# A change to a kernel

A Trainium2 kernel in raw Bass. Each change is traced through the code before it is run; then its result is given, and at the end why.

## The inputs

From the reference program:

~~~python
D_MODEL = 2048
BATCH = 1
SEQ = 256
DEPTH = 2
N_HEADS = 32
HEAD_DIM = 64
SWA_KV_HEADS = 4
SWA_WINDOW = 128
Q_BLOCK = 128
NSA_KV_HEADS = 4
CMP_LEN = 32
CMP_STRIDE = 16
CMP_HIDDEN = 512
SEL_LEN = 64
SEL_TOPK = 16
NSA_WINDOW = 512
D_FF = 5632
CONV_WIDTH = 3
RMS_EPS = 1e-6
MASK_VALUE = -1e30
FORCE_VALUE = 1e30
N_MIXERS = 2
N_SWA_LAYERS = (DEPTH + 1) // 2
N_NSA_LAYERS = DEPTH // 2
SWA_IN = N_HEADS * HEAD_DIM + 2 * SWA_KV_HEADS * HEAD_DIM
NSA_IN = N_HEADS * HEAD_DIM + 6 * NSA_KV_HEADS * HEAD_DIM + 3 * N_HEADS
F32 = jnp.float32
kernel_name = 'hybrid_swa_sink_nsa_convffn'
_drawn_inputs = setup_inputs
def setup_inputs(seed: int = 0) -> dict:
    key = jax.random.key(seed)
    ks = iter(jax.random.split(key, 32))
    def rnd(shape, scale):
        return jax.random.normal(next(ks), shape, jnp.float32) * scale
    HD = N_HEADS * HEAD_DIM
    return {
        'x': rnd((BATCH, SEQ, D_MODEL), 1.0),
        'norm_g': 1.0 + rnd((DEPTH, 4, D_MODEL), 0.02),
        'swa_w_in': rnd((N_SWA_LAYERS, D_MODEL, SWA_IN), D_MODEL ** -0.5),
        'swa_b_in': rnd((N_SWA_LAYERS, SWA_IN), 0.02),
        'swa_sinks': rnd((N_SWA_LAYERS, N_HEADS), 0.5),
        'swa_w_o': rnd((N_SWA_LAYERS, HD, D_MODEL), HD ** -0.5),
        'swa_b_o': rnd((N_SWA_LAYERS, D_MODEL), 0.02),
        'nsa_w_in': rnd((N_NSA_LAYERS, D_MODEL, NSA_IN), D_MODEL ** -0.5),
        'nsa_cmp_pe': rnd((N_NSA_LAYERS, 2, CMP_LEN, HEAD_DIM), 0.1),
        'nsa_cmp_w1': rnd((N_NSA_LAYERS, 2, CMP_LEN * HEAD_DIM, CMP_HIDDEN), (CMP_LEN * HEAD_DIM) ** -0.5),
        'nsa_cmp_b1': rnd((N_NSA_LAYERS, 2, CMP_HIDDEN), 0.02),
        'nsa_cmp_w2': rnd((N_NSA_LAYERS, 2, CMP_HIDDEN, HEAD_DIM), CMP_HIDDEN ** -0.5),
        'nsa_cmp_b2': rnd((N_NSA_LAYERS, 2, HEAD_DIM), 0.02),
        'nsa_w_o': rnd((N_NSA_LAYERS, HD, D_MODEL), HD ** -0.5),
        'ffn_w_gate': rnd((DEPTH, D_MODEL, D_FF), D_MODEL ** -0.5),
        'ffn_w_up': rnd((DEPTH, D_MODEL, D_FF), D_MODEL ** -0.5),
        'ffn_conv_w': rnd((DEPTH, CONV_WIDTH, D_FF), CONV_WIDTH ** -0.5),
        'ffn_conv_b': rnd((DEPTH, D_FF), 0.02),
        'ffn_w_down': rnd((DEPTH, D_FF, D_MODEL), D_FF ** -0.5),
    }
def setup_inputs(seed=0):
    import zlib
    import numpy as np
    out = dict(_drawn_inputs(seed))
    spreads = {}
    factors = {'nsa_cmp_b1': 6.862, 'nsa_cmp_b2': 4.131, 'ffn_conv_b': 3.557}
    for name, (base, spread) in spreads.items():
        noise = np.random.default_rng([zlib.crc32(name.encode()), seed]).standard_normal(out[name].shape)
        drawn = base * np.exp(spread * noise) if base else spread * noise
        out[name] = jnp.asarray(drawn.astype(out[name].dtype))
    for name, factor in factors.items():
        out[name] = (out[name] * factor).astype(out[name].dtype)
    return out
~~~

## The kernel

This version passes the check below. Parts that the changes do not touch are left out, as marked.

~~~python
from contextlib import ExitStack
import numpy as np
import concourse.bass as bass
from concourse import mybir
F32 = mybir.dt.float32
F32R = mybir.dt.float32r
ALU = mybir.AluOpType
ACT = mybir.ActivationFunctionType
P = 128
S = 256
D = 2048
F = 5632
HD = 64
NH = 32
GROUPS = 4
HPG = NH // GROUPS
KT = D // P
FT = F // P
UNIT = 512
UT = UNIT // P
NF = F // UNIT
CK = 2
# ... lines 23 to 36 left out
KV0, Q0, O0, FF0, DN0 = 0, 1, 5, 9, 31
KC1, KS1, KW1, WK1, WV1, Q1, O1, FF1, DN1 = 35, 36, 37, 38, 39, 40, 44, 48, 70
# ... lines 39 to 44 left out
X_BANKS = 3
BLOCKS = 16
LAG = 2
FIRST_SLOT = 3
COMPRESSED, COMPRESSED_TURNED = -1, -2
LAST_SLOT = 47
PAIR_ORDER = [(0, c) for c in range(5)] + [(1, 0), (0, 5)] + [(1, c) for c in range(1, 6)] + [(0, 6), (0, 7), (1, 6), (1, 7)]
PARTS = [(0, 0), (0, 1), (1, 0), (1, 1)]
HELD = 3
# ... lines 54 to 59 stand in the diff
def first_chunk(u):
    longer = min(max(u - DN0, 0), 4) + min(max(u - DN1, 0), 4)
    return CH * u + (CHF - CH) * longer
CHUNKS = first_chunk(UNITS)
MIXED_AT = first_chunk(KS1)
def used_up(u, c=CH - 1):
    return MIXED_AT + MIXED.index((u, c)) + 1
def freed_by(u, c=CH - 1):
    return MIXED.index((u, c)) + RING
def end_of(u):
    return first_chunk(u) + 14 if u in (O0, O1) else first_chunk(u + 1)
# ... lines 71 to 131 left out
def build_program(nc, x, gains, stream, b_in, b_o, sinks, conv, pe, b1, w2, b2k, b2v, w_gates, out):
    with ExitStack() as ctx:
# ... lines 134 to 137 left out
        sets = [ctx.enter_context(nc.psum_tensor(f"set{i}", [P, UT, 512], F32)) for i in range(2)]
# ... lines 139 to 141 left out
        norm_banks = [sets[0], sets[1], sets[0], sets[1], sets[1]]
# ... lines 143 to 177 left out
        with ExitStack() as c:
            hs = sb("hs", [KT, 2 * S], F32R, c)
# ... lines 180 to 256 left out
        hi_ready, lo_ready, chunk_used = sem("hi_ready"), sem("lo_ready"), sem("chunk_used")
        raw_first, hi_first, lo_first = sem("raw_first"), sem("hi_first"), sem("lo_first")
        h_hi_first, h_first = sem("h_hi_first"), sem("h_first")
        half_ready, evacuated = sem("half_ready"), sem("evacuated")
# ... lines 261 to 269 left out
        x_ready, x_turned, h_hi_ready, h_ready = sem("x_ready"), sem("x_turned"), sem("h_hi_ready"), sem("h_ready")
# ... lines 271 to 278 left out
        total_ready, recip_ready, probs_ready = sem("total_ready"), sem("recip_ready"), sem("probs_ready")
# ... lines 280 to 296 left out
        stacked = sem("stacked")
        summed, ffn_scaled = sem("summed"), sem("ffn_scaled")
        passed_dve, passed_pool = sem("passed_dve"), sem("passed_pool")
        out_ready, out_done = sem("out_ready"), sem("out_done")
        diag_part = sem("diag_part")
        N_CONST = 9
        def items_before(layer, g=0):
            return (0 if layer == 0 else GROUPS * HPG) + g * len(attention_items(layer))
# ... lines 305 to 314 stand in the diff
            return c + 1 if n == 0 else CH + (CH - CK) * (n - 1) + c - CK + 1
        def x_count(n, c):
            return (CH - CK) * (n - 1) + c - CK + 1
        def group_pair(layer, m):
            return divmod(m, len(attention_pairs(layer)))
        def pair_heads(layer, m):
            return attention_pairs(layer)[group_pair(layer, m)[1]]
        def pair_item(layer, m):
            return attention_items(layer)[pair_heads(layer, m)[0]]
        def item(layer, m, h):
            g, n = group_pair(layer, m)
# ... lines 326 to 328 left out
        def scaled_item(layer, m, h):
            g, n = group_pair(layer, m)
            return item(layer, m, h) if layer == 0 else item(layer, m, h) - (g + 1)
# ... lines 332 to 343 left out
        def set_of(u):
            if u in (KV0, KC1):
# ... lines 346 to 348 left out
            base = next(b for b in (DN1, FF1, O1, DN0, FF0, O0) if u >= b)
# ... lines 350 to 408 left out
        def _(pool):
# ... lines 410 to 477 left out
            def stack_pair(g, p):
                pool.wait_ge(turned_low, g + 1)
                if g > 0:
                    pool.wait_ge(o_ready, items_through(1, block_pairs(4 * (g - 1) + p)[1]))
                own = slice(p * PAIR_ROWS, (p + 1) * PAIR_ROWS)
                for k, part in enumerate((0, 1, 0)):
                    nc.gpsimd.tensor_copy(stack_c[k * PAIR_ROWS:(k + 1) * PAIR_ROWS, p, :],
                                          turned_c[own, part, :]).then_inc(stacked, 1)
                    pool.wait_ge(stacked, 3 * (UT * g + p) + k + 1)
            for layer in range(2):
                if layer == 1:
                    pool.wait_ge(chunk_used, first_chunk(KC1))
                    nc.gpsimd.memset(blocks[0][:, :, :, GROUPS * NC:HD].bitcast(F32), 0.0).then_inc(pads_ready, 1)
# ... lines 491 to 496 stand in the diff
                    pool.wait_ge(vc_rep_ready, 1)
                    mask_values()
                def normalize(m):
                    i, kind = pair_item(layer, m)
                    g = group_pair(layer, m)[0]
                    if kind == "cmp":
                        return
                    b, n = block_of(layer, m)
# ... lines 505 to 507 left out
                    for h, s in enumerate(pair_heads(layer, m)):
                        i, kind = attention_items(layer)[s]
                        if kind == "swa":
# ... lines 511 to 514 left out
                            nc.gpsimd.tensor_scalar(e[:, P:S], e[:, P:S], recip[:, n, h, 1:2], 1.0, ALU.mult,
                                                    ALU.mult).then_inc(probs_ready, 1)
# ... lines 517 to 522 left out
                        ins.then_inc(probs_ready, 1)
# ... lines 524 to 529 left out
                def next_bias(m):
                    g = group_pair(layer, m)[0]
                    if g == GROUPS - 1:
                        return
                    for h, s in enumerate(pair_heads(layer, m)):
                        i, kind = attention_items(layer)[s]
                        if kind == "sel":
                            continue
                        pool.wait_ge(scores_read, item(layer, m, h) + 1)
                        pool.sem_inc(passed_pool, 1)
# ... lines 540 to 554 stand in the diff
                ff = FF0 if layer == 0 else FF1
                pool.wait_ge(chunk_used, first_chunk(ff))
                nc.gpsimd.tensor_copy(cw[:].rearrange("p a b -> p (a b)"), conv_sb[:, layer, 0, :]).then_inc(cw_ready, 1)
                with pool.Fori(1, NF) as f:
                    pool.wait_ge(conv_step, f * 3 + layer * 3 * NF)
                    nc.gpsimd.tensor_copy(cw[:].rearrange("p a b -> p (a b)"),
                                          conv_sb[:, layer, f, :]).then_inc(cw_ready, 1)
        @block.tensor
        def _(pe):
            mm = nc.tensor.matmul
            def chunk(c, last_c, g, slot, u, rhs, width, kt0, at, tile_before=None, spread=0):
                w = width
                for j in range(CK):
                    first, final = c == 0 and j == 0, c == last_c and j == CK - 1
                    r = rhs(kt0 + j)
                    def high(t):
                        cols = slice(j * UNIT + t * P, j * UNIT + (t + 1) * P)
                        return mm(sets[set_of(u)][:, t, 0:2 * w], whi[:, slot, cols], r, start=first, stop=final)
# ... lines 573 to 579 stand in the diff
                        for t in range(UT):
                            high(t)
                        pe.wait_ge(*((lo_first, 1) if c == 0 else (lo_ready, g + 1)))
                        for t in range(UT):
                            low(t)
                        if c == 0:
                            pe.wait_ge(h_ready, 1)
                            pe.wait_ge(lo_ready, 1)
                        continue
                    for t in range(UT + 1):
# ... lines 590 to 598 left out
                        if final:
                            if t < UT:
                                low(t)
                            if t > 0:
                                last = high(t - 1)
                        else:
                            if t < UT:
                                high(t)
                            if t > 0:
                                last = low(t - 1)
                last.then_inc(chunk_used, 1)
# ... lines 610 to 622 left out
            def token_chunk(u, k, source, c, g, tile_before=None):
# ... lines 624 to 644 left out
                ins.then_inc(chunk_used, 1)
# ... lines 646 to 653 left out
            def last_chunks(u, k, source, n, between):
                for t in range(TT):
                    for c in range(n - HELD, n):
# ... lines 657 to 671 left out
                        if t == 1:
                            ins.then_inc(chunk_used, 1)
# ... lines 674 to 680 left out
            def turn_x(n, c):
                if n == 0:
                    pe.wait_ge(x_in[c], 16)
                    if c >= X_BANKS:
                        pe.wait_ge(x_copied, c - X_BANKS + 1)
                else:
                    pe.wait_ge(x_ready, x_count(n, c))
                if n == 4 and c >= UT:
                    pe.wait_ge(out_ready, c - UT + 1)
                for kt in range(CK):
                    for t in range(TT):
                        if n == 0:
                            o = norm_banks[n][:, c % X_BANKS, t * S + kt * P:t * S + (kt + 1) * P]
                            src = xT[:, c * CK + kt, t * P:(t + 1) * P]
                        else:
                            o = norm_banks[n][:, c % UT if n == 4 else turn_bank(c), kt * S + t * P:kt * S + (t + 1) * P]
                            src = x_sb[:, c, t, kt * P:(kt + 1) * P]
                        ins = nc.tensor.transpose(o, src, ident[:])
                ins.then_inc(x_turned, 1)
            def turn_part(n, c, t):
                pe.wait_ge(x_part, 4 * (n - 1) + CK * t + c + 1)
                for kt in range(CK):
                    ins = nc.tensor.transpose(turned_part(n, c, kt, t), x_sb[:, c, t, kt * P:(kt + 1) * P],
                                              ident[:])
                ins.then_inc(x_part_turned, 1)
            def between_norm(n):
                def between(t, c, j):
                    if (t, c, j) == (1, -1, 0):
                        turn_part(n, 0, 0)
                    if (t, c, j) == (1, -1, 1 if n == 1 else 0):
                        turn_part(n, 1, 0)
# ... lines 712 to 722 left out
            def first_chunks(n, u):
# ... lines 724 to 729 left out
                def high(c, j, tile, t):
                    return mm(tokens(sets[set_of(u)][:, tile, :], t), whi[:, (g + c) % RING, cols(j, tile)],
                              tokens(hs[:, CK * c + j, :], t), start=(c, j, t) == (0, 0, 0), stop=False)
                def high_both(c, j, tile):
                    return mm(sets[set_of(u)][:, tile, :], whi[:, (g + c) % RING, cols(j, tile)], hs[:, CK * c + j, :],
                              start=False, stop=False)
                def low(c, j, tile):
                    return mm(sets[set_of(u)][:, tile, S:2 * S], wlo[:, (g + c) % RING, cols(j, tile)], hs[:, CK * c + j, 0:S],
                              start=False, stop=False)
                def first_tokens(tiles):
                    for c, j in early:
                        pe.wait_ge(h_part, part_count(n, c, j, 0))
                        pe.wait_ge(hi_ready, g + c + 1)
                        for tile in tiles:
                            if (c, j) == (0, 0) and set_of(u) == 0 and tile != 1:
                                pe.wait_ge(evacuated, UT * (u - 1) + (CK * (tile - 1) if tile else 0))
                            high(c, j, tile, 0)
                first_tokens((0, 1, 2))
# ... lines 748 to 761 stand in the diff
                        last = low(0, j, tile)
                last.then_inc(chunk_used, 1)
                turn_x(n, CK)
                for j in range(CK):
                    pe.wait_ge(h_part, part_count(n, 1, j, 1))
                    for tile in range(UT):
                        if (1, j) in early:
                            high(1, j, tile, 1)
# ... lines 770 to 775 left out
                last.then_inc(chunk_used, 1)
# ... lines 777 to 779 left out
            def spread_r(n):
                if n == 0:
                    pe.wait_ge(post_in, 32)
                    nc.tensor.transpose(norm_banks[0][0:5 * KT, UT - 1, S:S + P], post_sb[:].rearrange("p a b -> p (a b)"),
                                        ident[:])
                pe.wait_ge(diag_ready, n + 1)
                mm(norm_banks[n][:, UT - 1, 0:S], ones[:], diag[:].rearrange("p a b -> p (a b)"), start=True,
                   stop=True).then_inc(r_spread, 1)
            def q_chunk(u, c, g, banks, tile_before=None):
                slot = g % RING
                for j in range(CK):
                    kt = CK * c + j
                    r = hs[:, kt, :]
# ... lines 793 to 816 left out
                ins.then_inc(chunk_used, 1)
# ... lines 818 to 824 left out
            def attention(layer, host):
# ... lines 826 to 831 left out
                def scores(m, n):
                    i, kind = pair_item(layer, m)
                    g = group_pair(layer, m)[0]
# ... lines 835 to 861 left out
                def turn(m, h):
# ... lines 863 to 865 left out
                    if pair_item(layer, m)[1] == "cmp":
                        pe.wait_ge(cmp_probs, group_pair(layer, m)[0] + 1)
# ... lines 868 to 870 left out
                    else:
                        pe.wait_ge(probs_ready, scaled_item(layer, m, h) + 1)
# ... lines 873 to 877 left out
                def outputs(m, n):
                    i, kind = pair_item(layer, m)
                    g = group_pair(layer, m)[0]
# ... lines 881 to 914 left out
                def blocks_before(tile):
                    for b, k in scoring[tile]:
# ... lines 917 to 920 left out
                        if b < BLOCKS and k in (0, 2):
                            pairs = block_pairs(b)
                            last_group = group_pair(layer, pairs[0])[0] == GROUPS - 1
                            if last_group or k == 0:
                                scores(pairs[k // 2], k // 2)
                            if k == 0 and not last_group:
# ... lines 927 to 942 left out
            def compress_chunk(u, c, g):
                n = u - WK1
                if c == 0:
                    pe.wait_ge(block_ready, n + 1)
                    pe.wait_ge(pads_ready, n + 1)
                    pe.wait_ge(evacuated, UT * (KC1 + 1))
# ... lines 949 to 955 left out
                ins.then_inc(chunk_used, 1)
# ... lines 957 to 963 left out
            def gate_products(c):
                o = sets[1][0:96, 1, :]
                if c == 0:
                    pe.wait_ge(wg_ready, 1)
                    pe.wait_ge(evacuated, UT * (KC1 + 1))
                for kt in (CK * c, CK * c + 1):
                    mm(o, wg_split[:, kt, 0, :], hs[:, kt, :], start=kt == 0, stop=False)
                    ins = mm(o[:, S:2 * S], wg_split[:, kt, 1, :], hs[:, kt, 0:S], start=False, stop=kt == KT - 1)
# ... lines 972 to 1028 left out
            for layer in range(2):
                q0, o0, ff, dn = ((Q0, O0, FF0, DN0), (Q1, O1, FF1, DN1))[layer]
                n = 2 * layer
                if layer == 0:
# ... lines 1033 to 1036 left out
                    unit(KV0, hs, waits=h_waits(n))
                else:
                    first_chunks(n, KC1)
                    unit(KC1, hs, waits=h_waits(n), done=CK)
# ... lines 1041 to 1058 left out
                unit(ff, hs, waits=h_waits(n), done=CK)
                spread_r(n)
                unit(ff + 1, hs, spread=n)
                with pe.Fori(0, NF - 1) as f:
                    for u in (ff + 2, ff + 3):
                        unit(u, hs, lp=(f, 2 * CH, 2 * UT))
# ... lines 1065 to 1090 left out
        def _(act):
            A = nc.scalar.activation
            def split(g0, more=0, turn=0):
                slot = g0 % RING
                act.wait_ge(raw_in[slot], turn + 16 * (g0 // RING + 1))
                if g0 >= RING:
                    act.wait_ge(chunk_used, more + (g0 - RING + 1))
                A(whi[:, slot, :], raw[:, slot, :], ACT.Copy).then_inc(hi_ready, 1)
            def loop_terms(lp):
                return (lp[0] * lp[1], lp[0] * (lp[1] // RING * 16), lp[0] * lp[2]) if lp else (0, 0, 0)
            def unit_first_half(u, lp=None, bias_of=None, scale=1.0, width=S, by_tile=False):
                more, _, more_e = loop_terms(lp)
                act.wait_ge(chunk_used, more + (first_chunk(u) + CH))
                st = set_of(u)
                if bias_of is None:
                    if scale == 1.0 and not by_tile:
                        A(half[:, st, :, 0:width], sets[st][:, :, 0:width], ACT.Copy).then_inc(half_ready, UT)
                    else:
                        for t in range(UT):
                            A(half[:, st, t, :], sets[st][:, t, 0:S], ACT.Copy, scale=scale).then_inc(half_ready, 1)
                else:
                    for t in range(UT):
                        A(half[:, st, t, :], sets[st][:, t, 0:S], ACT.Identity, bias=bias_of(t),
# ... lines 1114 to 1126 left out
            def load_sqrt():
                A(spare[:], eps[:], ACT.Sqrt)
            def take_root(k):
                act.wait_ge(total_sq, k + 1)
                A(root[:], sq_total[:], ACT.Sqrt, bias=eps[:], scale=1.0 / D).then_inc(root_ready, 1)
            def square_x(n, q):
                if n > 0 and q == 0:
                    act.wait_ge(x_part, 4 * n)
                elif n > 0:
                    act.wait_ge(x_ready, x_count(n, CK * q + 1))
                else:
                    act.wait_ge(x_copied, CK * (q + 1))
                for t in range(TT):
                    if q > 0:
                        act.wait_ge(x_squared, 8 * n + 2 * (q - 1) + t + 1)
                    elif n > 0:
                        act.wait_ge(y_squared, 8 * n - 1 + t)
                    A(unread[:, t, :].rearrange("p (a f) -> p a f", a=CK), x_sb[:, q * CK:(q + 1) * CK, t, :], ACT.Square,
                      accum_out=sq_x[:, t, q:q + 1]).then_inc(x_squared, 1)
            def high_of_part(n, gain, c, kt, t):
                k = CK * c + kt
                if kt == 0:
                    act.wait_ge(x_part_turned, 4 * (n - 1) + CK * t + c + 1)
                A(hs[:, k, t * P:(t + 1) * P], turned_part(n, c, kt, t), ACT.Copy,
                  scale=g_sb[:, gain, k:k + 1]).then_inc(h_hi_part, 1)
            def high_of_h(n, gain, c):
                act.wait_ge(x_turned, rest_count(n, c))
                for kt in range(CK):
                    ins = A(hs[:, c * CK + kt, 0:S], norm_banks[n][:, turn_bank(c), kt * S:(kt + 1) * S], ACT.Copy,
                            scale=g_sb[:, gain, c * CK + kt:c * CK + kt + 1])
                ins.then_inc(h_hi_ready, 1)
            def high_of_x(c):
                act.wait_ge(x_in[c], 16)
                for kt in range(CK):
                    k = c * CK + kt
                    ins = A(hs[:, k, 0:S], xT[:, k, :], ACT.Copy, scale=g_sb[:, 0, k:k + 1])
                    if k == 0:
                        ins.then_inc(h_hi_first, 1)
                ins.then_inc(h_hi_ready, 1)
            def bias_kv(which):
                act.wait_ge(summed, which + 1)
                t = (k_raw, v_raw)[which]
                for f in range(2):
                    b = 16 + 2 * which + f
                    A(t[:, 0, f, :], t[:, 0, f, :], ACT.Identity, bias=b_in_sb[:, b:b + 1]).then_inc(kv_biased, 1)
            def split_first():
                for j in range(CK):
                    act.wait_ge((raw_first, raw_in[0])[j], 16)
                    A(whi[:, 0, j * UNIT:(j + 1) * UNIT], raw[:, 0, j * UNIT:(j + 1) * UNIT],
                      ACT.Copy).then_inc((hi_first, hi_ready)[j], 1)
            def first_norm():
# ... lines 1178 to 1181 left out
                for c in range(CH):
# ... lines 1183 to 1187 left out
                    if c in (4, 6):
                        square_x(0, c // 2 - 2)
                split(first_chunk(Q0))
                square_x(0, 2)
                split(first_chunk(Q0) + 1)
                square_x(0, 3)
                take_root(0)
                split(first_chunk(Q0) + 2)
                unit_first_half(KV0)
# ... lines 1197 to 1201 left out
            def prenorm(n, gain, u):
                g0 = first_chunk(u)
                split(g0 + 1)
                for c, kt in PARTS[:3]:
                    high_of_part(n, gain, c, kt, 0)
                if n > 1:
                    high_of_part(n, gain, 1, 1, 0)
                y_evac(u - 1, n - 1, 3, (1,))()
                if n == 1:
                    act.wait_ge(h_part, part_count(n, 1, 0, 0))
                    high_of_part(n, gain, 1, 1, 0)
                for c, kt in PARTS:
                    high_of_part(n, gain, c, kt, 1)
                split(g0 + 2)
                for c in range(CK, CH):
# ... lines 1217 to 1226 stand in the diff
                    for t in tiles:
                        act.wait_ge(y_first if t == 0 else chunk_used, 4 * n + k + 1 if t == 0 else end_of(u))
                        src = sets[0][:, CK * (k % 2) + t, :]
                        if biased:
                            act.wait_ge(evacuated, UT * u + CK * (t + 1))
                            src = y[:, CK * k:CK * (k + 1), t, :]
                        if k > 0:
                            act.wait_ge(y_squared, 8 * n + 2 * (k - 1) + t + 1)
# ... lines 1235 to 1237 left out
                        A(dst, src, ACT.Square, accum_out=sq_y[:, t, k:k + 1]).then_inc(y_squared, 1)
                        if k == 3:
                            act.wait_ge(y_squared, 8 * n + 7 + t)
                            act.wait_ge(y_part_ready, n + 1)
                            A(root[:, t:t + 1], sq_y[:, t, 3:4], ACT.Sqrt, bias=y_part[:, t:t + 1],
                              scale=1.0 / D).then_inc(y_root, 1)
                return evac
            def attention(layer, host):
# ... lines 1246 to 1249 left out
                def copy_turned(m, h):
                    act.wait_ge(probs_turned, item(layer, m, h) + 1)
                    if pair_item(layer, m)[1] == "cmp":
                        if m > 0:
                            act.wait_ge(stacked, 3 * UT * group_pair(layer, m)[0])
                        A(scored_c[:], ps_turned[:, 0:S], ACT.Copy)
                        A(turned_c[:, 0, :], ps_turned[:, 0:S], ACT.Copy).then_inc(turned_copied, 1)
# ... lines 1257 to 1263 left out
                    A(turned[:, n, h, 0:wide], ps_turned[:, 0:wide], ACT.Copy).then_inc(turned_copied, 1)
                def copy_scores(m):
                    g = group_pair(layer, m)[0]
# ... lines 1267 to 1269 left out
                    A(scored_c[:], ps_scores[0][1][:, 0:S], ACT.Copy).then_inc(cmp_copied, 1)
                def exponents(m, h):
                    g, n = group_pair(layer, m)
                    i, kind = attention_items(layer)[attention_pairs(layer)[n][h]]
                    if kind == "cmp":
                        act.wait_ge(cmp_step, g * 6 + 3)
                        A(probs_c[:], probs_c[:], ACT.Exp, scale=-1.0).then_inc(exp_ready, 1)
# ... lines 1277 to 1280 left out
                    for t in range(TT):
                        cols = slice(ends[t], ends[t + 1])
                        ins = A(probs[:, pair_block % 2, b, h, cols], scored[:, b, h, cols], ACT.Exp, bias=neg_max[:, b, h, t:t + 1],
                                scale=-1.0, accum_out=sums[:, b, h, t:t + 1])
                    if kind == "swa":
                        ins = A(sink_e[:, b, h, :], neg_max[:, b, h, :], ACT.Exp,
                                bias=sinks_sb[:, g * HPG + i:g * HPG + i + 1])
                    ins.then_inc(exp_ready, 1)
                def pair_high(m):
                    g = group_pair(layer, m)[0]
                    p = pair_item(layer, m)[0] // 2
                    act.wait_ge(o_ready, items_through(layer, m))
                    A(os_[:, g * 4 + p, 0:S], ps_o[:, 0:S], ACT.Copy).then_inc(o_hi_ready, 1)
                def twin_high(m):
                    act.wait_ge(o_ready, items_through(layer, m + 1))
                    A(os_[:, m:m + 2, 0:S], ps_o[:].rearrange("p (a s) -> p a s", a=2), ACT.Copy).then_inc(o_hi_ready, 2)
# ... lines 1297 to 1339 left out
            for layer in range(2):
                q0, o0, ff, dn = ((Q0, O0, FF0, DN0), (Q1, O1, FF1, DN1))[layer]
                if layer == 0:
                    first_norm()
                else:
                    prenorm(2, 4, KC1)
                    def kc_evac():
# ... lines 1347 to 1350 left out
                        unit_first_half(KC1)
                    unit(KC1, kc_evac, done=CH)
                def block_high(n):
                    act.wait_ge(block_built, n + 1)
                    A(blocks[n][:, :, 0, 0:GROUPS * NC], block_f[:], ACT.Copy).then_inc(block_hi, 1)
                def gate_weights_high():
                    act.wait_ge(late_in, 64)
                    A(wg_split[:, :, 0, :], wg_raw[:], ACT.Copy).then_inc(wg_hi, 1)
                def copy_z(n):
                    act.wait_ge(chunk_used, used_up(WK1 + n))
# ... lines 1361 to 1364 left out
                    A(z_sb[:], sets[1][:, 3 * n, :], ACT.Copy).then_inc(z_ready, 1)
                def copy_gates():
                    act.wait_ge(gate_dot, 1)
                    A(gate_t[0:96, :], sets[1][0:96, 1, 0:S], ACT.Copy).then_inc(gate_half, 1)
                def hidden_units():
                    act.wait_ge(z_folded, 2)
                    for n in range(2):
                        for t in range(UT):
                            at_t = n * S + t * HD
                            ins = A(cmp_h[:, n, t, :], sets[1][:, 2, at_t:at_t + GROUPS * NC],
                                    ACT.Gelu_apprx_tanh, bias=b1_sb[:, n, t:t + 1])
                    ins.then_inc(cmp_h_ready, 1)
                def copy_values():
                    for w in range(2):
                        act.wait_ge(v_turned, 2 + w)
                        A(v_nat[:, w].rearrange("p a b -> p (a b)"), sets[1][:, 1 - w, :], ACT.Copy).then_inc(v_ready, 1)
                def after_values():
                    if layer == 0:
                        act.wait_ge(v_turned, 1)
                        A(v_nat[:, 0].rearrange("p a b -> p (a b)"), sets[1][:, 0, :], ACT.Copy).then_inc(v_ready, 1)
# ... lines 1385 to 1387 left out
                    A(gates[:].rearrange("p a b -> p (a b)"), ps_turned[:, S:S + TT * 96], ACT.Exp,
                      scale=-1.0).then_inc(gate_exp, 1)
                    act.wait_ge(cmp_made, 1)
                    for par in range(2):
                        hp = slice(par * HD, (par + 1) * HD)
                        ins = A(kc_all[hp].rearrange("p (g a n) -> p g a n", g=GROUPS, a=2)[:, :, par, 0:NC],
# ... lines 1394 to 1397 left out
                    A(vc_all[0:GROUPS * NC, :], ps_o[0:GROUPS * NC, 0:HD], ACT.Copy).then_inc(vc_ready, 1)
                def q_bias(u):
                    if layer == 1:
                        return
                    for t in range(UT):
                        act.wait_ge(prepared, 2)
                        act.wait_ge(q_scaled, UT * (u - Q0) + t + 1)
                        A(qg[:, t, :], qg[:, t, :], ACT.Identity,
                          bias=b_q[:, UT * (u - Q0) + t:UT * (u - Q0) + t + 1]).then_inc(evacuated, 1)
                def copy_repeated():
                    act.wait_ge(vc_rep_done, 1)
                    A(vc_rep[:, 0, :], sets[1][:, 0, 0:GROUPS * HD], ACT.Copy).then_inc(vc_rep_hi, 1)
# ... lines 1410 to 1445 left out
                act.wait_ge(chunk_used, first_chunk(o0))
# ... lines 1447 to 1455 left out
                def ffn_pair(ff, lp, f, first=False):
# ... lines 1457 to 1462 left out
                    A(gate[:], gate[:], ACT.Silu).then_inc(gate_ready, 1)
# ... lines 1464 to 1468 left out
                    A(hid[:, bass.ds(f * UT, UT), 0:S], gate[:], ACT.Copy).then_inc(hid_hi, 1)
# ... lines 1470 to 1472 left out
                act.wait_ge(chunk_used, first_chunk(dn))
# ... lines 1474 to 1477 left out
            for c in range(CH):
                act.wait_ge(x_turned, rest_count(4, c + CK))
                for part in [slice(0, CK)] if c < CH - 1 else [slice(0, 1), slice(1, 2)]:
                    A(out_f[:, c * CK + part.start:c * CK + part.stop, :],
                      norm_banks[4][:, c % UT, part.start * S:part.stop * S].rearrange("p (a s) -> p a s", s=S),
                      ACT.Copy).then_inc(out_ready, 1)
        @block.vector
        def _(dve):
            V = nc.vector
            def split(g0, more=0):
                slot = g0 % RING
                dve.wait_ge(hi_ready, more + (g0 + 1))
                V.tensor_tensor(wlo[:, slot, :], raw[:, slot, :], whi[:, slot, :].bitcast(F32),
                                ALU.subtract).then_inc(lo_ready, 1)
# ... lines 1492 to 1532 left out
                V.reciprocal(r_token[:, t:t + 1], root[:, t:t + 1]).then_inc(y_inverse, 1)
                dve.wait_ge(y_inverse, TT * n + t + 1)
            def low_of_part(n, gain, c, kt, t):
                k = CK * c + kt
                dve.wait_ge(h_hi_part, part_count(n, c, kt if (n, c, t) == (1, 1, 0) or (c, t) == (0, 1) else 1, t))
                V.scalar_tensor_tensor(hs[:, k, S + t * P:S + (t + 1) * P], turned_part(n, c, kt, t),
                                       g_sb[:, gain, k:k + 1], hs[:, k, t * P:(t + 1) * P].bitcast(F32),
                                       ALU.mult, ALU.subtract).then_inc(h_part, 1)
            def low_of_h(n, gain, c):
                dve.wait_ge(h_hi_ready, rest_count(n, c))
                for kt in range(CK):
                    k = c * CK + kt
                    ins = V.scalar_tensor_tensor(hs[:, k, S:2 * S], norm_banks[n][:, turn_bank(c), kt * S:(kt + 1) * S],
                                                 g_sb[:, gain, k:k + 1], hs[:, k, 0:S].bitcast(F32),
                                                 ALU.mult, ALU.subtract)
                ins.then_inc(h_ready, 1)
            def make_diag():
                for t in range(TT):
                    ins = V.tensor_scalar(diag[:, t, :], ident[:], r_token[:, t:t + 1], None, ALU.mult)
                ins.then_inc(diag_ready, 1)
            def low_of_x(c):
                for kt in range(CK):
                    k = c * CK + kt
                    dve.wait_ge(*((h_hi_first, 1) if k == 0 else (h_hi_ready, c + 1)))
                    ins = V.scalar_tensor_tensor(hs[:, k, S:2 * S], xT[:, k, :], g_sb[:, 0, k:k + 1],
                                                 hs[:, k, 0:S].bitcast(F32), ALU.mult, ALU.subtract)
# ... lines 1559 to 1561 left out
            def copy_x(c):
                dve.wait_ge(x_turned, c + 1)
                V.tensor_copy(x_sb[:, c].rearrange("p t f -> p (t f)"), norm_banks[0][:, c % X_BANKS, :]).then_inc(x_copied, 1)
# ... lines 1565 to 1570 left out
            def first_norm():
# ... lines 1572 to 1587 left out
                add_halves(KV0, lambda t: (k_raw if t < 2 else v_raw)[:, 0, t % 2, :])
                split(first_chunk(Q0) + RING - 1)
            def after_q0_split(c):
                if c == RING:
                    spread_to_rnorm(0)
                if c == RING + 1:
                    times_r(KV0, k_raw[:, 0], 1)
                if c == RING + 2:
                    times_r(KV0, v_raw[:, 0], 2)
# ... lines 1597 to 1608 left out
            def bias_y(u, n, k, t):
                bias_row = bo_rows[:, k * UNIT:(k + 1) * UNIT].rearrange("p (a f) -> p a f", a=CK)
                dve.wait_ge(y_first if t == 0 else chunk_used, 4 * n + k + 1 if t == 0 else end_of(u))
# ... lines 1612 to 1614 left out
            def scale_y(u, n, k, t):
                cols = slice(k * UNIT, (k + 1) * UNIT)
                gain = gain_rows[:, cols].rearrange("p (a f) -> p a f", a=CK)
                part = y[:, CK * k:CK * (k + 1), t, :]
                dve.wait_ge(y_squared, 8 * n + 2 * k + t + 1)
                if O0 <= u < O0 + 4:
                    V.tensor_tensor(part, part, gain, ALU.mult).then_inc(y_scaled, 1)
                    return
                V.tensor_tensor(part, sets[0][:, CK * (k % 2) + t, :].rearrange("p (a f) -> p a f", a=CK), gain,
                                ALU.mult).then_inc(evacuated, CK)
            def y_evac(u, n, k):
                def evac():
# ... lines 1627 to 1635 left out
                    for t in range(TT if k < 3 else 1):
                        scale_y(u, n, k, t)
# ... lines 1638 to 1640 left out
            def add_y(lo, hi, done, by, tiles=(0, 1)):
                for t in tiles:
                    ins = V.scalar_tensor_tensor(x_sb[:, lo:hi, t, :], y[:, lo:hi, t, :], r_token[:, t:t + 1],
                                                 x_sb[:, lo:hi, t, :], ALU.mult, ALU.add)
                if done is not None:
                    ins.then_inc(done, by)
            def last_norm(n, u_last):
                dve.wait_ge(evacuated, UT * u_last + CK)
# ... lines 1649 to 1653 left out
                ins.then_inc(x_ready, 1)
                for c in range(3, CH):
                    add_y(c, c + 1, x_ready, 1)
                    if c == 4:
                        scale_y(u_last, n, 3, 1)
                        dve.wait_ge(evacuated, UT * (u_last + 1))
            def norms(n, u_last, gain, u):
                g0 = first_chunk(u)
                biased = n == 0
                if biased:
                    bias_y(u_last, n, 3, 0)
                    dve.wait_ge(y_scaled, 6)
                else:
                    dve.wait_ge(evacuated, UT * u_last)
                inverse_of_y(n, 0)
                for c in range(CK):
                    add_y(c, c + 1, x_part, 1, (0,))
                scale_y(u_last, n, 3, 0)
                add_y(2, 4, None, 0, (0,))
                for c, kt in PARTS[:2]:
                    low_of_part(n + 1, gain, c, kt, 0)
                if biased:
# ... lines 1676 to 1704 stand in the diff
                low_of_h(n + 1, gain, 5)
                split(g0 + 5)
# ... lines 1707 to 1717 stand in the diff
                    V.tensor_copy(post_rows[0:5 * KT, :], norm_banks[0][0:5 * KT, UT - 1, S:S + P]).then_inc(rows_turned, 1)
                V.tensor_copy(rnorm[:], norm_banks[n][:, UT - 1, 0:S]).then_inc(rnorm_ready, 1)
                dve.wait_ge(rnorm_ready, n + 1)
            def times_r(u, t, k):
                dve.wait_ge(evacuated, UT * (u + 1))
                V.tensor_tensor(t, t, row_of_r(t.shape[1]), ALU.mult).then_inc(summed, 1)
                dve.wait_ge(summed, k)
            def attention(layer, host):
# ... lines 1726 to 1729 left out
                def add_bias(m, h):
                    g, n = group_pair(layer, m)
# ... lines 1732 to 1758 left out
                def reciprocals(m):
                    g = group_pair(layer, m)[0]
# ... lines 1761 to 1776 left out
                    if layer == 1 and pair_block > 0:
                        dve.wait_ge(probs_ready, scaled_item(layer, block_pairs(pair_block - 1)[b], -1) + 1)
                    if layer == 0 and m >= 2:
                        dve.wait_ge(probs_ready, scaled_item(layer, m - 2, -1) + 1)
# ... lines 1781 to 1791 left out
                def pair_low(m):
                    g = group_pair(layer, m)[0]
# ... lines 1794 to 1832 left out
            def attention_unit(u, evac, step):
                g0 = first_chunk(u)
                for tile in range(CH * UT):
                    step(tile)
                    if u < KC1 and tile == CH * UT - 2:
# ... lines 1838 to 1840 left out
                if u > KC1:
# ... lines 1842 to 1871 left out
            for layer in range(2):
                q0, o0, ff, dn = ((Q0, O0, FF0, DN0), (Q1, O1, FF1, DN1))[layer]
                if layer == 0:
                    first_norm()
                else:
                    def kc_evac():
                        spread_to_rnorm(2)
                        add_halves(KC1, lambda t: kc_raw[:, t // 2, t % 2, :])
                    unit(KC1, kc_evac, done=CH)
                    times_r(KC1, kc_raw[:].rearrange("p a b s -> p (a b) s"), 3)
# ... lines 1882 to 1890 left out
                def read_kv(n):
                    dve.wait_ge(chunk_used, used_up((KS1, KW1)[n]))
# ... lines 1893 to 1911 left out
                def q_evac(u, halves=(0, 1)):
                    g = u - q0
                    for half_unit in halves:
                        if half_unit == 0:
                            dve.wait_ge(q_first, GROUPS * layer + g + 1)
                        else:
                            dve.wait_ge(chunk_used, first_chunk(u) + CH)
# ... lines 1919 to 2009 left out
                if layer == 0:
                    norms(n + 1, dn + 3, 4, KC1)
# ... lines 2012 to 2025 left out
    for layer in range(2):
# ... lines 2027 to 2061 left out
~~~

## The check

Each version is built for the chip and then run in the instruction-level simulator with its race detector on. The run must end, and the outputs must be finite and agree with the reference within bounds. A version can fail by a data race, a semaphore race, a deadlock, NaN or inf, wrong values, a read of memory that it has not written, or a refusal by the build. The simulator fills memory that was never written with NaN and refuses most reads of bytes that still belong to an earlier tile.

## Change 1, to the kernel above

~~~diff
--- before.py
+++ after.py
@@ -54,6 +54,8 @@
 PAIR_ROWS = 2 * NP
 STACK_ROWS = 3 * PAIR_ROWS
 STACK_AFTER = {3: (0,), 5: (1,), 7: (2, 3)}
+LAST_STACK_BEFORE = {3: (0,), 5: (1,), 7: (2,)}
+LAST_STACK_AFTER = {7: (3,)}
 BLOCK_SPLITS = (8, 10, 12, 14)
 FIRST_PRODUCTS = 10
 OUT_PARTS = [(0, 4, 2), (4, 8, 4), (8, 12, 6), (12, 14, 7), (14, 15, 8), (15, 16, 9)]
@@ -305,10 +307,10 @@
         def bias_before(layer):
             return 0 if layer == 0 else HPG + 3 * HPG
         def turned_part(n, c, kt, t):
-            b = c if t == 0 or c == 1 else (2, 0)[kt]
+            b = c if t == 0 else (2, 0)[kt] if c == 0 else 3 if n == 1 else 1
             return norm_banks[n][:, b, t * S + kt * P:t * S + (kt + 1) * P]
         def turn_bank(c):
-            return 3 if c == CK else (c + 1) % CK
+            return 2 if c == CK else (c + 1) % CK
         def part_count(n, c, kt, t):
             return 8 * (n - 1) + 4 * t + CK * c + kt + 1
         def rest_count(n, c):
@@ -491,6 +493,8 @@
                     nc.gpsimd.memset(blocks[1][:, :, :, GROUPS * NC:HD].bitcast(F32), 0.0).then_inc(pads_ready, 1)
                 else:
                     pool.wait_ge(chunk_used, 2)
+                if layer == 1:
+                    pool.wait_ge(chunk_used, end_of(KC1))
                 bias_tables(layer)
                 if layer == 1:
                     pool.wait_ge(gates_ready, 1)
@@ -540,15 +544,21 @@
                         t = bias_c[:].rearrange("p a b n -> p (a b n)") if kind == "cmp" else bias[:, i, :]
                         nc.gpsimd.tensor_scalar(t, t, 0.25, 1.0, ALU.mult, ALU.mult).then_inc(bias_ready, 1)
                 for m in range(PAIRS[layer]):
+                    g, r = group_pair(layer, m)
+                    last_group = layer == 1 and g == GROUPS - 1
+                    if last_group and r in LAST_STACK_BEFORE:
+                        pool.wait_ge(probs_ready, scaled_item(layer, m - 1, -1) + 1)
+                        for p in LAST_STACK_BEFORE[r]:
+                            stack_pair(g, p)
                     normalize(m)
                     next_bias(m)
                     if layer == 0 and m > 0:
                         mask_turned(m - 1)
                     if layer == 1:
-                        g, r = group_pair(layer, m)
-                        if r in STACK_AFTER:
+                        after = LAST_STACK_AFTER if last_group else STACK_AFTER
+                        if r in after:
                             pool.wait_ge(probs_ready, scaled_item(layer, m, -1) + 1)
-                        for p in STACK_AFTER.get(r, ()):
+                        for p in after.get(r, ()):
                             stack_pair(g, p)
                 if layer == 0:
                     mask_turned(PAIRS[0] - 1)
@@ -573,7 +583,7 @@
                     def low(t):
                         cols = slice(j * UNIT + t * P, j * UNIT + (t + 1) * P)
                         return mm(sets[set_of(u)][:, t, w:2 * w], wlo[:, slot, cols], r[:, 0:w], start=False, stop=False)
-                    if u == KV0 and j == 0 and c < last_c:
+                    if (u == KV0 and j == 0 and c < last_c) or (u in (FF0, KC1, FF1) and j == 0 and c in (2, 3)):
                         if c == 0:
                             pe.wait_ge(h_first, 1)
                         pe.wait_ge(*((hi_first, 1) if c == 0 else (hi_ready, g + 1)))
@@ -748,14 +758,15 @@
                 if n < 3:
                     first_tokens((3,))
                 turn_part(n, 0, 1)
+                turn_part(n, 1, 1)
                 for j in range(CK):
                     pe.wait_ge(h_part, part_count(n, 0, j, 1))
-                    for tile in range(UT):
-                        if n == 3 and (j, tile) == (0, 3):
-                            first_tokens((3,))
+                    for tile in range(UT if n < 3 else UT - 1):
                         high(0, j, tile, 1)
-                    if j == 0:
-                        turn_part(n, 1, 1)
+                if n == 3:
+                    first_tokens((3,))
+                    for j in range(CK):
+                        high(0, j, 3, 1)
                 pe.wait_ge(lo_ready, g + 1)
                 for j in range(CK):
                     for tile in range(UT):
@@ -1217,10 +1228,9 @@
                     high_of_h(n, gain, c)
                     if c <= 6:
                         split(g0 + c + 1)
-                    if c <= 5:
-                        square_x(n, c - 2)
-                    if c == 6:
-                        take_root(n)
+                    if 3 <= c <= 6:
+                        square_x(n, c - 3)
+                take_root(n)
             def y_evac(u, n, k, tiles=(0, 1)):
                 biased = O0 <= u < O0 + 4
                 def evac():
@@ -1676,29 +1686,30 @@
                     bias_y(u_last, n, 3, 1)
                 for c, kt in PARTS[2:3] if biased else PARTS[2:]:
                     low_of_part(n + 1, gain, c, kt, 0)
+                add_y(4, 6, None, 0, (0,))
                 inverse_of_y(n, 1)
                 for c in range(CK):
                     add_y(c, c + 1, x_part, 1, (1,))
                 if biased:
                     low_of_part(n + 1, gain, 1, 1, 0)
-                scale_y(u_last, n, 3, 1)
                 for c, kt in PARTS[:2]:
                     low_of_part(n + 1, gain, c, kt, 1)
                 add_y(2, 3, x_ready, 1, (1,))
+                scale_y(u_last, n, 3, 1)
                 for c, kt in PARTS[2:]:
                     low_of_part(n + 1, gain, c, kt, 1)
                 split(g0 + 1)
-                low_of_h(n + 1, gain, 2)
                 if biased:
                     dve.wait_ge(y_scaled, 8)
                 else:
                     dve.wait_ge(evacuated, UT * (u_last + 1))
                 add_y(3, 4, x_ready, 1, (1,))
+                low_of_h(n + 1, gain, 2)
                 split(g0 + 2)
+                add_y(4, 5, x_ready, 1, (1,))
                 low_of_h(n + 1, gain, 3)
-                add_y(4, 5, x_ready, 1)
                 split(g0 + 3)
-                add_y(5, 6, x_ready, 1)
+                add_y(5, 6, x_ready, 1, (1,))
                 low_of_h(n + 1, gain, 4)
                 split(g0 + 4)
                 add_y(6, 7, x_ready, 1)
@@ -1707,11 +1718,11 @@
                 add_y(7, 8, x_ready, 1)
                 low_of_h(n + 1, gain, 6)
                 split(g0 + 6)
+                split(g0 + 7)
+                low_of_h(n + 1, gain, 7)
                 token_sum(sq_x, x_squared, 8 * (n + 2))
-                split(g0 + 7)
                 token_inverse(n + 1)
                 make_diag()
-                low_of_h(n + 1, gain, 7)
             def spread_to_rnorm(n):
                 dve.wait_ge(r_spread, n + 1)
                 if n == 0:
~~~

### Trace

1. Hunks in order.
   - Constants: `LAST_STACK_BEFORE`, `LAST_STACK_AFTER`.
   - `turned_part`: part (c=1, t=1) goes to bank 3 for n=1, else bank 1. `turn_bank(2)` goes from 3 to 2.
   - Pool: an extra `chunk_used >= end_of(KC1)` before `bias_tables(1)`.
   - Pool: for the last group, stacking moves ahead of `normalize` at r=3, 5, 7; p=3 stays after r=7.
   - PE `chunk`: the split high/low path also serves FF0, KC1, FF1 at j=0, c=2 and 3.
   - PE `first_chunks`: `turn_part(n, 1, 1)` moves before the t=1 waits; for n=3 tile 3 moves behind tiles 0 to 2.
   - ACT `prenorm`: `square_x` runs one chunk later, `take_root` after the loop.
   - DVE `norms`: `add_y`, `scale_y`, `low_of_h` and the last split reordered; `add_y` for chunks 4 and 5 cut by token tile.

2. Bank map from `norm_banks`: n=1 and 3 use sets[1], n=2 uses sets[0]. Parts with t=0 lie in banks 0 and 1, columns 0:256. Part (0, t=1) has kt=0 in bank 2 (256:384) and kt=1 in bank 0 (384:512). Part (1, t=1) is in bank 3 or 1, columns 256:512. Rest chunks c=2..7 use banks 2,0,1,0,1,0.

3. Does the earlier `turn_part(n, 1, 1)` write bank 1 while ACT or DVE still read part (1, t=0) there? The Trainium skill's PSUM page says two engines on one bank and quadrant collide even at different columns. For n=2 and 3, `turn_part` waits `x_part >= 4(n-1)+4`. In `norms`, that increment comes from `add_y(1, 2, x_part, 1, (1,))`, issued after `low_of_part` for `PARTS[2:]`, t=0. Those lows waited for the ACT highs. VectorE is a strict FIFO queue, and `inverse_of_y(n, 1)` with its own wait lies between. The bank 1 readers are finished. For n=1 the low of (1, kt=1, t=0) comes after that `x_part`, so bank 1 would collide; there the code picks bank 3.

4. Bank 3 of sets[1] at n=1: FF0's products go elsewhere, since the norm holds sets[1] and the O0 tiles are read from `sets[0]`. The earlier version put `turn_x(1, 2)` in the same bank shortly afterwards. Attention's last PSUM readers feed `os_`, which the O0 products consume before this point; the bank declarations are left out. The later `spread_r(1)` write to bank 3 waits `diag_ready`, which DVE gives after every `low_of_part`.

5. Does `turn_x(n, 2)` overwrite part (0, kt=0, t=1) in bank 2? PE first waits `h_part` for (0, j, 1), j=0 and 1, and `x_ready` for chunk 2, given by `add_y(2, 3, x_ready, 1, (1,))` after both lows. Readers are done. For n=2, bank 2 of sets[0] also held y unit 3, t=0; `scale_y(u_last, n, 3, 0)` comes before the t=0 lows on DVE, so it is clear too. Bank 3 held y t=1, whose `scale_y` now runs later, but no n=2 transposition writes bank 3 any more.

6. The alternating banks under the new DVE order:
   - c=3, bank 0: `add_y(3, 4)` follows the low of (0, 1, 1).
   - c=4, bank 1: `add_y(4, 5, ..., (1,))` now precedes `low_of_h(3)`, but bank 1's last readers are the c=1 parts, all earlier.
   - c=5, bank 0: `add_y(5, 6)` comes after `low_of_h(3)`.
   - c=6, bank 1: after `low_of_h(4)`.
   - c=7, bank 0: after `low_of_h(5)`.

   Each reuse has its reader ahead of the `x_ready` step.

7. Values of x. `add_y(4, 6, None, 0, (0,))` reads y chunks 4 and 5, unit k=2. The opening wait (`y_scaled >= 6`, or `evacuated >= UT*u_last`) covers k=0 to 2 on both tiles. r_token tile 0 is ready from `inverse_of_y(n, 0)`. The later calls add only t=1, so no chunk is added twice. `x_ready` still steps chunk 2,3,4,5,6,7, matching `x_count`. Chunks 6 and 7 need k=3, t=1; the `y_scaled >= 8` or `evacuated >= UT*(u_last+1)` wait still precedes them, after the moved `scale_y`.

8. Deadlock around n=3, tile 3? PE's `first_tokens((3,))` needs `evacuated` from `scale_y(.., 3, 1)`. DVE reaches it after the lows of (0, ·, 1), whose transpositions PE has already issued. Its `y_squared` comes from `y_evac(u - 1, n - 1, 3, (1,))`, ahead of the t=1 highs on ACT. The lows of (1, ·, 1) need `turn_part(n, 1, 1)`, also issued already. Tile 3's start matmul still precedes its t=1 products, so the accumulation is right.

9. ACT and DVE tail: c=3..6 give q=0..3. At c=6, `square_x(n, 3)` waits chunk 7 of `x_ready`, which DVE gives after `low_of_h(5)`; high 5 is already done. DVE then runs `low_of_h(6)`, splits 6 and 7, and `low_of_h(7)`, needing highs 6, 7 and `hi_ready` of g0+7, all before `take_root` on ACT. `token_sum` then feeds `take_root`, and `token_inverse` follows. No cycle.

10. PSUM collisions between ACT and DVE on the moved part: `low_of_part` for (c, t)=(1, 1) waits for kt=1's high, so ACT has left the bank. For (0, 1) kt=0 and kt=1 lie in different banks.

11. `chunk` at c=2, 3: j=0 waits `hi_ready >= g+1`, four highs, `lo_ready >= g+1`, four lows, then `continue`. `first` and `final` are False; j=1 sets `last`, so `chunk_used` steps once. FF0, KC1 and FF1 are called with `done=CK` and no `tile_before` or `spread`, so the skipped path drops no such hook. Where `waits` is called is left out.

12. Pool's `end_of(KC1)`: both `pads_ready` memsets precede it in layer 1, and KC1's products use the stream, ACT and DVE. No printed KC1 wait leads back to the bias tables. The semaphore only grows.

13. Last-group stacking. `stacked` is still counted p=0,1,2,3, so 3*(12+p)+k+1 holds. `o_ready` targets blocks 8, 9, 10, two or more behind the pairs being normalized, so PE need not have pair r first. The remaining question is whether `turned_low >= 4` can arrive before pair r=3 is normalized. It depends on the compressed pair at the group's start, which `normalize` skips; the PE schedule that places its transposition is left out, and no printed line puts it behind r=3. The `probs_ready` wait is on Pool's own earlier increments. `next_bias` returns at once for the last group.

14. Forecast: no certain fault appears. The riskiest new access is the bank 1 transposition of step 3, closed by the `x_part` wait; the residual doubt is the unseen PE order of step 13. The version is expected to pass.

Verdict before the run: it passes the check (chance of passing: 80 in 100).

### Result

The version passed the check.

## Why change 1 passed

A near version failed with a data race:

~~~text
PsumBankConflict: PSUM bank conflict (core 0): PE WRITE(set0) and the earlier DVE READ(set0) both use PSUM bank 3, partitions 0-31, and nothing orders them: the earlier instruction is DVE instruction #910 and engine PE is only synchronized with DVE instructions through #909.
Prior Instruction I-13395 : DVE TensorTensor out=[dt.float32@y_set+3328:[[4096, 128], [512, 2], [1, 256]]] in=[dt.float32@set0_set+1536:[[2048, 128], [1, 512]], dt.float32@gain_rows_set+1536:[[2048, 128], [1, 512]]] op=AluOpType.mult  update:S[evacuated]+=2
[cut]
~~~

From that version to this one:

~~~diff
--- before.py
+++ after.py
@@ -310,6 +310,6 @@
             b = c if t == 0 else (2, 0)[kt] if c == 0 else 3 if n == 1 else 1
             return norm_banks[n][:, b, t * S + kt * P:t * S + (kt + 1) * P]
-        def turn_bank(n, c):
-            return 3 if c == CK and n > 1 else 1 if c == CK else (c + 1) % CK
+        def turn_bank(c):
+            return 2 if c == CK else (c + 1) % CK
         def part_count(n, c, kt, t):
             return 8 * (n - 1) + 4 * t + CK * c + kt + 1
@@ -704,5 +704,5 @@
                             src = xT[:, c * CK + kt, t * P:(t + 1) * P]
                         else:
-                            o = norm_banks[n][:, c % UT if n == 4 else turn_bank(n, c), kt * S + t * P:kt * S + (t + 1) * P]
+                            o = norm_banks[n][:, c % UT if n == 4 else turn_bank(c), kt * S + t * P:kt * S + (t + 1) * P]
                             src = x_sb[:, c, t, kt * P:(kt + 1) * P]
                         ins = nc.tensor.transpose(o, src, ident[:])
@@ -1164,5 +1164,5 @@
                 act.wait_ge(x_turned, rest_count(n, c))
                 for kt in range(CK):
-                    ins = A(hs[:, c * CK + kt, 0:S], norm_banks[n][:, turn_bank(n, c), kt * S:(kt + 1) * S], ACT.Copy,
+                    ins = A(hs[:, c * CK + kt, 0:S], norm_banks[n][:, turn_bank(c), kt * S:(kt + 1) * S], ACT.Copy,
                             scale=g_sb[:, gain, c * CK + kt:c * CK + kt + 1])
                 ins.then_inc(h_hi_ready, 1)
@@ -1553,5 +1553,5 @@
                 for kt in range(CK):
                     k = c * CK + kt
-                    ins = V.scalar_tensor_tensor(hs[:, k, S:2 * S], norm_banks[n][:, turn_bank(n, c), kt * S:(kt + 1) * S],
+                    ins = V.scalar_tensor_tensor(hs[:, k, S:2 * S], norm_banks[n][:, turn_bank(c), kt * S:(kt + 1) * S],
                                                  g_sb[:, gain, k:k + 1], hs[:, k, 0:S].bitcast(F32),
                                                  ALU.mult, ALU.subtract)
~~~

The easiest place to break was the transposition of chunk 2 at n=2, in `sets[0]`. In the kernel before the change its bank 3 was safe, because `scale_y(u_last, n, 3, 1)` stood ahead of `add_y(2, 3, x_ready, 1, (1,))` on DVE. The change puts `scale_y` after it, so the wait `x_ready >= x_count(2, 2)` (7) no longer covers that read of bank 3.

This version closes it with `return 2 if c == CK`. Bank 2's last DVE readers are `scale_y(u_last, n, 3, 0)` and the low of part (0, kt=0, t=1), both issued before that `add_y`, and each of them first waits for ACT's read of the same data; PE also waits `h_part` first.

The near version kept `3 if c == CK and n > 1`. Its message names DVE reading `set0` from offset 1536, bank 3, into `y` from 3328, which is chunk 6, t=1: `scale_y` with k=3, t=1. PE was ordered only through #909, the instruction before it. The PE instruction is cut from the message; likely it is `turn_x(2, 2)`, with #909 the `add_y`.

The deciding rule, from the message and the Trainium skill's PSUM page, is that two engines on one bank and quadrant must be ordered. The clean simulator run settles nothing about the chip; that is not run.

The trace in hindsight. The forecast was right. Step 5 decided it: it took the readers of bank 2 in turn and noted that at n=2 `scale_y` for t=1 "now runs later" while no transposition writes bank 3 any more. That is exactly the near version's conflict. Step 4 leaned on left-out bank declarations, step 11 on the left-out call of `waits`, and step 13 on the left-out PE schedule around `turned_low`. The pass settles the step 13 doubt and the deadlock question of step 8 for the simulator.

To carry over. When an evacuation is moved behind a semaphore increment that lets TensorE reuse PSUM, recheck each bank written after that wait against every read now issued after the increment, set by set.
